# A change to a kernel

A Trainium2 kernel in Tile. Each change is traced through the code before it is run; then its result is given, and at the end why.

## The inputs

From the reference program:

~~~python
D_MODEL = 2048
BATCH = 1
SEQ = 256
DEPTH = 1
CHUNK = 64
N_MEM = 256
MIX_WIDTH = D_MODEL
CONV_CH = MIX_WIDTH // 2
CONV_WIDTH = 31
SGU_CH = MIX_WIDTH - CONV_CH
SGU_GROUPS = 8
SGU_GROUP_DIM = SGU_CH // SGU_GROUPS
GMLP_CHUNK = 128
XA_HEADS = 4
XA_HEAD_DIM = D_MODEL // XA_HEADS
D_FF = 5632
MACARON_SCALE = 0.5
RMS_EPS = 1e-6
LN_EPS = 1e-5
kernel_name = "hybrid_conformer_conv_gmlp_macaron"
_drawn_inputs = setup_inputs
def setup_inputs(seed: int = 0) -> dict:
    key = jax.random.key(seed)
    ks = jax.random.split(key, 32)
    L, D, F = DEPTH, D_MODEL, D_FF
    def nrm(k, shape, fan_in):
        return jax.random.normal(k, shape, jnp.float32) * (fan_in ** -0.5)
    def gain(k, shape):
        return 1.0 + 0.05 * jax.random.normal(k, shape, jnp.float32)
    def bias(k, shape, s=0.02):
        return s * jax.random.normal(k, shape, jnp.float32)
    return {
        "x": jax.random.normal(ks[0], (BATCH, SEQ, D), jnp.float32),
        "mem": jax.random.normal(ks[1], (BATCH, N_MEM, D), jnp.float32),
        "ffn1_norm": gain(ks[2], (L, D)),
        "ffn1_w_in": nrm(ks[3], (L, D, 2 * F), D),
        "ffn1_w_out": nrm(ks[4], (L, F, D), F),
        "mix_norm": gain(ks[5], (L, D)),
        "w_mix_in": nrm(ks[6], (L, D, 2 * CONV_CH + 2 * SGU_CH), D),
        "conv_w": nrm(ks[7], (L, CONV_WIDTH, CONV_CH), CONV_WIDTH),
        "conv_b": bias(ks[8], (L, CONV_CH)),
        "conv_ln_g": gain(ks[9], (L, CONV_CH)),
        "conv_ln_b": bias(ks[10], (L, CONV_CH)),
        "sgu_ln_g": gain(ks[11], (L, SGU_CH)),
        "sgu_ln_b": bias(ks[12], (L, SGU_CH)),
        "sgu_w": nrm(ks[13], (L, SGU_GROUPS, GMLP_CHUNK, GMLP_CHUNK), GMLP_CHUNK),
        "sgu_b": 1.0 + 0.1 * jax.random.normal(ks[14], (L, SGU_GROUPS, GMLP_CHUNK), jnp.float32),
        "out_norm_conv": gain(ks[15], (L, CONV_CH)),
        "out_norm_sgu": gain(ks[16], (L, SGU_CH)),
        "w_mix_out": nrm(ks[17], (L, MIX_WIDTH, D), MIX_WIDTH),
        "xattn_norm": gain(ks[18], (L, D)),
        "mem_norm": gain(ks[19], (L, D)),
        "w_q": nrm(ks[20], (L, D, D), D),
        "w_kv": nrm(ks[21], (L, D, 2 * D), D),
        "w_o": nrm(ks[22], (L, D, D), D),
        "ffn2_norm": gain(ks[23], (L, D)),
        "ffn2_w_in": nrm(ks[24], (L, D, 2 * F), D),
        "ffn2_w_out": nrm(ks[25], (L, F, D), F),
        "final_norm": gain(ks[26], (D,)),
    }
def setup_inputs(seed=0):
    import zlib
    import numpy as np
    out = dict(_drawn_inputs(seed))
    spreads = {}
    factors = {'conv_b': 2.772,
     'conv_ln_b': 5.714,
     'sgu_ln_g': 3.541,
     'sgu_ln_b': 8.0,
     'xattn_norm': 8.0,
     'mem_norm': 8.0,
     'ffn2_norm': 3.941}
    for name, (base, spread) in spreads.items():
        noise = np.random.default_rng([zlib.crc32(name.encode()), seed]).standard_normal(out[name].shape)
        drawn = base * np.exp(spread * noise) if base else spread * noise
        out[name] = __import__('jax').numpy.asarray(drawn.astype(out[name].dtype))
    for name, factor in factors.items():
        out[name] = (out[name] * factor).astype(out[name].dtype)
    return out
~~~

## The kernel

This version passes the check below.

~~~python
from collections import deque
from contextlib import ExitStack
import numpy as np
import concourse.bass as bass
import concourse.tile as tile
from concourse import mybir
from concourse._compat import with_exitstack
from concourse.masks import make_identity
F32 = mybir.dt.float32
F32R = mybir.dt.float32r
AF = mybir.ActivationFunctionType
ALU = mybir.AluOpType
AX = mybir.AxisListType
P = 128
D = 2048
T = 256
M = 256
F = 5632
KD = D // P
KF = F // P
CC = 1024
NCT = CC // P
TAPS = 31
PAD = TAPS - 1
HEADS = 4
HD = D // HEADS
KH = HD // P
RMS_EPS = 1e-6
LN_EPS = 1e-5
SCALE = float(HD) ** -0.5
PV_SIZES = [
    ("ffn1_norm", KD), ("mix_norm", KD), ("xattn_norm", KD), ("mem_norm", KD), ("ffn2_norm", KD),
    ("conv_b", NCT), ("conv_ln_g", NCT), ("conv_ln_b", NCT), ("out_norm_conv", NCT),
    ("out_norm_sgu", NCT), ("conv_w", NCT * TAPS),
]
PV = {}
_at = 0
for _n, _s in PV_SIZES:
    PV[_n] = (_at, _s)
    _at += _s
NPV = _at
def cuts(n, most):
    parts = -(-n // most)
    at, out = 0, []
    for i in range(parts):
        size = n // parts + (i < n % parts)
        out.append((at, size))
        at += size
    return out
@with_exitstack
def layer(ctx: ExitStack, tc: tile.TileContext, a: dict):
    nc = tc.nc
    out = a["out"]
    const = ctx.enter_context(tc.tile_pool(name="const", bufs=1))
    big = ctx.enter_context(tc.tile_pool(name="big", bufs=2))
    wraw = ctx.enter_context(tc.tile_pool(name="wraw", bufs=4))
    whl = ctx.enter_context(tc.tile_pool(name="whl", bufs=3))
    ev = ctx.enter_context(tc.tile_pool(name="ev", bufs=2))
    st = ctx.enter_context(tc.tile_pool(name="st", bufs=1))
    ps = ctx.enter_context(tc.tile_pool(name="ps", bufs=6, space=bass.MemoryType.PSUM))
    pa = ctx.enter_context(tc.tile_pool(name="pa", bufs=2, space=bass.MemoryType.PSUM))
    later = deque()
    budget = [0.0]
    newest = [None]
    def put(cost, *parts):
        later.extend((cost, p) for p in parts)
    def beside(us):
        budget[0] = min(budget[0] + us, us) if later else 0.0
        while later and budget[0] > 0:
            cost, part = later.popleft()
            with tc.issue_after(newest[0].ins):
                part()
            budget[0] -= cost
    def finish():
        while later:
            later.popleft()[1]()
    def weights(src, kk, n, hl=None):
        raw = wraw.tile([P, 1024], F32, name="raw")
        size = kk * n
        nc.sync.dma_start(out=raw[:, :size].rearrange("p (k n) -> p k n", n=n), in_=src)
        if hl is None:
            hl = whl.tile([P, 2, 1024], F32R, name="hl")
        nc.scalar.copy(out=hl[:, 0, :size], in_=raw[:, :size])
        newest[0] = nc.vector.tensor_tensor(
            out=hl[:, 1, :size], in0=raw[:, :size], in1=hl[:, 0, :size].bitcast(F32), op=ALU.subtract
        )
        v = hl[:, :, :size].rearrange("p two (k n) -> p two k n", n=n)
        return v[:, 0], v[:, 1]
    def split(hi, lo, x):
        nc.scalar.copy(out=hi, in_=x)
        nc.vector.tensor_tensor(out=lo, in0=x, in1=hi.bitcast(F32), op=ALU.subtract)
    def product(acc, w_hi, w_lo, x_hl, first, last):
        nc.tensor.matmul(acc, lhsT=w_hi, rhs=x_hl, start=first, stop=False, skip_group_check=True)
        nc.tensor.matmul(acc[:, 0], lhsT=w_lo, rhs=x_hl[:, 0], start=False, stop=last, skip_group_check=True)
    def product_joint(acc, w_hi, w_lo, x_hl, first, last):
        d = acc[:, 0]
        nc.tensor.matmul(d, lhsT=w_hi, rhs=x_hl[:, 0], start=first, stop=False, skip_group_check=True)
        nc.tensor.matmul(d, lhsT=w_hi, rhs=x_hl[:, 1], start=False, stop=False, skip_group_check=True)
        nc.tensor.matmul(d, lhsT=w_lo, rhs=x_hl[:, 0], start=False, stop=last, skip_group_check=True)
    def product_part(acc, w, k0, kk, x_hl, per, first, last, joint=False):
        hi, lo = weights(w[:, k0:k0 + kk, :], kk, P)
        for k in range(kk):
            f, l = first and k == 0, last and k == kk - 1
            (product_joint if joint else product)(acc, hi[:, k], lo[:, k], x_hl(k0 + k), f, l)
        beside(per)
    def gemm_t(w, x_hl, per=0.0, acc=None, ks=None, joint=False):
        return ahead([w], x_hl, per, [acc], ks, joint)[0]
    def ahead(ws, x_hl, per=0.0, accs=None, ks=None, joint=False, end=True):
        started = accs is not None and accs[0] is not None
        if not started:
            accs = [ps.tile([P, 2, 256], F32, name="acc") for _ in ws]
        ks = ks or cuts(ws[0].shape[1], 8)
        for i, (k0, kk) in enumerate(ks):
            for w, acc in zip(ws, accs):
                product_part(acc, w, k0, kk, x_hl, per, i == 0 and not started, end and i == len(ks) - 1, joint)
        return accs
    def gemm_n(w, x_hl, per=0.0):
        acc = [ps.tile([P, 2, 256], F32, name="acc").rearrange("p a b -> p (a b)") for _ in range(2)]
        nk = w.shape[1]
        for k0 in range(0, nk, 2):
            kk = min(2, nk - k0)
            hi, lo = weights(w[:, k0:k0 + kk, :], kk, 512)
            for k in range(kk):
                x = x_hl(k0 + k)
                for t in range(2):
                    s = slice(t * P, (t + 1) * P)
                    nc.tensor.matmul(acc[t], lhsT=x[:, 0, s], rhs=hi[:, k], start=k0 + k == 0, stop=False)
                    nc.tensor.matmul(acc[t], lhsT=x[:, 0, s], rhs=lo[:, k], start=False, stop=False)
                    nc.tensor.matmul(acc[t], lhsT=x[:, 1, s], rhs=hi[:, k], start=False, stop=k0 + k == nk - 1)
            beside(per)
        return acc
    def joined(acc, dst):
        nc.scalar.copy(out=dst, in_=acc[:, 1])
        nc.vector.tensor_tensor(out=dst, in0=dst, in1=acc[:, 0], op=ALU.add)
    ones = const.tile([P, P], F32, name="ones")
    nc.vector.memset(ones, 1.0)
    ident = const.tile([P, P], F32, name="ident")
    make_identity(nc, ident)
    pv = const.tile([P, NPV], F32, name="pv")
    xT = const.tile([P, KD, T], F32, name="xT")
    def col(name, k):
        return pv[:, PV[name][0] + k:PV[name][0] + k + 1]
    def inverse_root(dst, src, scale, eps):
        n = dst.shape[-1]
        v = st.tile([P, n], F32, name=f"rv{n}")
        t = st.tile([P, n], F32, name=f"rt{n}")
        nc.vector.tensor_scalar(out=v, in0=src, scalar1=scale, scalar2=eps, op0=ALU.mult, op1=ALU.add)
        nc.scalar.activation(out=t, in_=v, func=AF.Sqrt)
        nc.vector.reciprocal(out=dst, in_=t)
        nc.vector.tensor_tensor(out=t, in0=dst, in1=dst, op=ALU.mult)
        nc.vector.scalar_tensor_tensor(out=t, in0=t, scalar=-0.5, in1=v, op0=ALU.mult, op1=ALU.mult)
        nc.vector.scalar_tensor_tensor(out=dst, in0=t, scalar=1.5, in1=dst, op0=ALU.add, op1=ALU.mult)
    def square_into(acc, x, first):
        if first:
            nc.scalar.activation(out=acc, in_=x, func=AF.Square)
        else:
            sq = ev.tile([P, T], F32, name="sq")
            nc.scalar.activation(out=sq, in_=x, func=AF.Square)
            nc.vector.tensor_tensor(out=acc, in0=acc, in1=sq, op=ALU.add)
    def over_partitions(acc):
        tot = pa.tile([P, 2, T], F32, name="aux")
        nc.tensor.matmul(tot[:, 0], lhsT=ones, rhs=acc, start=True, stop=True)
        return tot[:, 0]
    def rms_rows(acc, n, name):
        r = st.tile([P, T], F32, name=name)
        inverse_root(r, over_partitions(acc), 1.0 / n, RMS_EPS)
        return r
    def rms_cols(acc, n, name):
        tot = pa.tile([P, 2, T], F32, name="aux")
        for t in range(2):
            nc.tensor.matmul(tot[:, 0, t:t + 1], lhsT=acc[:, t * P:(t + 1) * P], rhs=ones[:, 0:1], start=True, stop=True)
        r = st.tile([P, 2], F32, name=name)
        inverse_root(r, tot[:, 0, 0:2], 1.0 / n, RMS_EPS)
        return r
    def gained(dst, k, x, g):
        nc.scalar.activation(out=dst[:, k, 0], in_=x, func=AF.Copy, scale=g)
        nc.vector.scalar_tensor_tensor(
            out=dst[:, k, 1], in0=x, scalar=g, in1=dst[:, k, 0].bitcast(F32), op0=ALU.mult, op1=ALU.subtract
        )
    def gained_tile(norm):
        return big.tile([P, KD, 2, T], F32R, name="x_hl", tag="S")
    def residual(acc, f, scale, x_hl, norm, ss):
        for half in range(2):
            nc.vector.scalar_tensor_tensor(
                out=xT[:, f], in0=acc[:, half], scalar=scale, in1=xT[:, f], op0=ALU.mult, op1=ALU.add
            )
        gained(x_hl, f, xT[:, f], col(norm, f))
        square_into(ss, xT[:, f], f == 0)
    def swiglu_in(x_hl, root, w_in, hA, hB, first, hold, per):
        waiting = []
        r = None
        for j in range(KF):
            if j == 0:
                accs = first()
            else:
                accs = [gemm_t(w_in[j, i], lambda k: x_hl[:, k], per=per) for i in range(2)]
            waiting.append((j, accs))
            if j < hold:
                continue
            if r is None:
                r = root()
            for i, (gate, up) in waiting:
                tg = ev.tile([P, T], F32, name="tg")
                tu = ev.tile([P, T], F32, name="tu")
                joined(gate, tg)
                nc.vector.tensor_tensor(out=tg, in0=tg, in1=r, op=ALU.mult)
                nc.scalar.activation(out=tg, in_=tg, func=AF.Silu)
                joined(up, tu)
                nc.vector.tensor_tensor(out=tu, in0=tu, in1=r, op=ALU.mult)
                nc.vector.tensor_tensor(out=tu, in0=tu, in1=tg, op=ALU.mult)
                dst = hA[:, i] if i < KD else hB[:, i - KD]
                split(dst[:, 0], dst[:, 1], tu)
            waiting = []
    def h_of(hA, hB):
        return lambda k: hA[:, k] if k < KD else hB[:, k - KD]
    x_hl = gained_tile("ffn1_norm")
    ss = st.tile([P, T], F32, name="ss", bufs=2)
    def first_pair():
        accs = [ps.tile([P, 2, 256], F32, name="acc") for _ in range(2)]
        head = PV["mix_norm"][0]
        for k0 in range(0, KD, 2):
            nc.sync.dma_start(out=xT[:, k0:k0 + 2], in_=a["xT"][:, k0:k0 + 2])
            if k0 == 0:
                nc.scalar.dma_start(out=pv[:, :head], in_=a["pv"][:, :head])
            if k0 == 4:
                nc.scalar.dma_start(out=pv[:, head:], in_=a["pv"][:, head:])
            raw = wraw.tile([P, 1024], F32, name="raw")
            hl = whl.tile([P, 2, 1024], F32R, name="hl")
            nc.sync.dma_start(
                out=raw[:, :512].rearrange("p (g k n) -> p g k n", g=2, k=2),
                in_=a["ffn1_w_in"][0][:, :, k0:k0 + 2, :].rearrange("g p k n -> p g k n"),
            )
            for k in range(k0, k0 + 2):
                gained(x_hl, k, xT[:, k], col("ffn1_norm", k))
            split(hl[:, 0, :512], hl[:, 1, :512], raw[:, :512])
            w = hl[:, :, :512].rearrange("p two (g k n) -> p two g k n", g=2, k=2)
            for k in range(2):
                for g in range(2):
                    product(accs[g], w[:, 0, g, k], w[:, 1, g, k], x_hl[:, k0 + k], k0 + k == 0, k0 + k == KD - 1)
        return accs
    def x_squares(k):
        return lambda: square_into(ss, xT[:, k], k == 0)
    with tc.tile_pool(name="ffn1", bufs=1) as pool:
        hA = big.tile([P, KD, 2, T], F32R, name="hA", tag="S")
        hB = pool.tile([P, KF - KD, 2, T], F32R, name="hB")
        sm = st.tile([P, T], F32, name="sm")
        def memory_squares(c):
            def go():
                raw = wraw.tile([P, 1024], F32, name="raw")
                nc.sync.dma_start(out=raw, in_=a["memT"][:, 4 * c:4 * c + 4].rearrange("p k t -> p (k t)"))
                for k in range(4):
                    square_into(sm, raw[:, k * M:(k + 1) * M], c == 0 and k == 0)
            return go
        put(0.34, *[x_squares(k) for k in range(KD)])
        put(1.4, *[memory_squares(c) for c in range(4)])
        swiglu_in(x_hl, lambda: rms_rows(ss, D, "r_x"), a["ffn1_w_in"], hA, hB, first_pair, 1, 1.4)
        finish()
        r_m = rms_rows(sm, D, "r_m")
        r_mt = rms_cols(sm, D, "r_mt")
        x_hl = gained_tile("mix_norm")
        ss = st.tile([P, T], F32, name="ss", bufs=2)
        for f in range(KD):
            acc = gemm_t(a["ffn1_w_out"][f], h_of(hA, hB))
            residual(acc, f, 0.5, x_hl, "mix_norm", ss)
    with tc.tile_pool(name="mid", bufs=1) as mid:
        kT = mid.tile([P, KD, M], F32, name="kT")
        vv = mid.tile([P, 2, D], F32, name="vv")
        with tc.tile_pool(name="mix", bufs=1) as pool:
            wT = pool.tile([P, NCT, P], F32, name="wT")
            gb = pool.tile([P, 2, CC], F32, name="gb", tag="eight")
            bs = pool.tile([P, NCT, P], F32, name="bs")
            nc.sync.dma_start(out=wT, in_=a["sgu_wT"])
            nc.vector.memset(wT[64:128, :, 0:64], 0.0)
            nc.sync.dma_start(out=gb, in_=a["sgu_ln"].partition_broadcast(P))
            nc.sync.dma_start(out=bs, in_=a["sgu_b"].partition_broadcast(P))
            m_hl = big.tile([P, KD, 2, M], F32R, name="m_hl", tag="S")
            def memory_parts(c):
                def go():
                    raw = wraw.tile([P, 1024], F32, name="raw")
                    nc.sync.dma_start(out=raw, in_=a["memT"][:, 4 * c:4 * c + 4].rearrange("p k t -> p (k t)"))
                    for k in range(4):
                        gained(m_hl, 4 * c + k, raw[:, k * M:(k + 1) * M], col("mem_norm", 4 * c + k))
                return go
            put(1.6, *[memory_parts(c) for c in range(4)])
            y = pool.tile([P, NCT, T], F32, name="y")
            mu = st.tile([P, T], F32, name="mu")
            def tap(j, pad, i, half):
                w = col("conv_w", j * TAPS + i)
                def go():
                    if i == 0:
                        nc.vector.tensor_scalar(
                            out=y[:, j], in0=pad[:, i:i + T], scalar1=w, scalar2=col("conv_b", j),
                            op0=ALU.mult, op1=ALU.add,
                        )
                    elif i == 1:
                        nc.vector.tensor_scalar(out=half, in0=pad[:, i:i + T], scalar1=w, scalar2=None, op0=ALU.mult)
                    else:
                        d = y[:, j] if i % 2 == 0 else half
                        nc.vector.scalar_tensor_tensor(
                            out=d, in0=pad[:, i:i + T], scalar=w, in1=d, op0=ALU.mult, op1=ALU.add
                        )
                return go
            def conv_sum(j, half):
                def go():
                    nc.vector.tensor_tensor(out=y[:, j], in0=y[:, j], in1=half, op=ALU.add)
                    if j == 1:
                        nc.vector.tensor_tensor(out=mu, in0=y[:, 0], in1=y[:, 1], op=ALU.add)
                    elif j > 1:
                        nc.vector.tensor_tensor(out=mu, in0=mu, in1=y[:, j], op=ALU.add)
                return go
            for j in range(NCT):
                ws = [a["w_mix_in"][j], a["w_mix_in"][NCT + j]]
                if j == 0:
                    accs = ahead(ws, lambda k: x_hl[:, k], per=1.0, joint=True)
                    r_x = rms_rows(ss, D, "r_x")
                    r_t = rms_cols(ss, D, "r_t")
                else:
                    accs = [gemm_t(w, lambda k: x_hl[:, k], per=1.0, joint=True) for w in ws]
                tv = ev.tile([P, T], F32, name="tg")
                tg = ev.tile([P, T], F32, name="tu")
                nc.vector.tensor_tensor(out=tg, in0=accs[1][:, 0], in1=r_x, op=ALU.mult)
                nc.scalar.activation(out=tg, in_=tg, func=AF.Sigmoid)
                nc.vector.tensor_tensor(out=tv, in0=accs[0][:, 0], in1=r_x, op=ALU.mult)
                pad = pool.tile([P, PAD + T], F32, name="pad", bufs=6)
                half = pool.tile([P, T], F32, name="half", bufs=2)
                nc.gpsimd.memset(pad[:, 0:PAD], 0.0)
                nc.vector.tensor_tensor(out=pad[:, PAD:], in0=tv, in1=tg, op=ALU.mult)
                put(0.4, *[tap(j, pad, i, half) for i in range(TAPS)])
                put(0.7, conv_sum(j, half))
            c_state = {}
            def conv_mean():
                c_state["mu"] = over_partitions(mu)
            def conv_centre(j):
                def go():
                    nc.vector.scalar_tensor_tensor(
                        out=y[:, j], in0=c_state["mu"], scalar=-1.0 / CC, in1=y[:, j], op0=ALU.mult, op1=ALU.add
                    )
                    if j == 0:
                        c_state["ss"] = st.tile([P, T], F32, name="ss", bufs=2)
                    square_into(c_state["ss"], y[:, j], j == 0)
                return go
            def conv_deviation():
                c_state["r"] = st.tile([P, T], F32, name="r_c")
                inverse_root(c_state["r"], over_partitions(c_state["ss"]), 1.0 / CC, LN_EPS)
            def conv_swish(j):
                def go():
                    nc.vector.tensor_tensor(out=y[:, j], in0=y[:, j], in1=c_state["r"], op=ALU.mult)
                    nc.scalar.activation(
                        out=y[:, j], in_=y[:, j], func=AF.Silu, scale=col("conv_ln_g", j), bias=col("conv_ln_b", j)
                    )
                    if j == 0:
                        c_state["ss"] = st.tile([P, T], F32, name="ss", bufs=2)
                    square_into(c_state["ss"], y[:, j], j == 0)
                return go
            def conv_rms():
                c_state["r"] = rms_rows(c_state["ss"], CC, "r_c")
            def out_parts(j, src, norm, at, r):
                def go():
                    t = ev.tile([P, T], F32, name="tg")
                    nc.vector.scalar_tensor_tensor(
                        out=t, in0=src[:, j], scalar=col(norm, j), in1=r(), op0=ALU.mult, op1=ALU.mult
                    )
                    split(at()[:, 0], at()[:, 1], t)
                return go
            vs = pool.tile([P, 2, CC], F32, name="vs")
            for n in range(2):
                acc = gemm_n(a["w_mix_v"][n], lambda k: x_hl[:, k], per=1.35)
                for t in range(2):
                    nc.scalar.activation(
                        out=vs[:, t, n * 512:(n + 1) * 512], in_=acc[t], func=AF.Gelu, scale=r_t[:, t:t + 1]
                    )
            mv = [st.tile([P, 2], F32, name=f"mv{t}") for t in range(2)]
            def gate_stats(t):
                def go():
                    stats = st.tile([P, 2, 6], F32, name=f"stats{t}")
                    for n in range(2):
                        nc.vector.bn_stats(out=stats[:, n], in_=vs[:, t, n * 512:(n + 1) * 512])
                    nc.vector.bn_aggr(out=mv[t], in_=stats)
                    inverse_root(mv[t][:, 1:2], mv[t][:, 1:2], 1.0, LN_EPS)
                    nc.vector.tensor_scalar(
                        out=mv[t][:, 0:1], in0=mv[t][:, 0:1], scalar1=mv[t][:, 1:2], scalar2=-1.0,
                        op0=ALU.mult, op1=ALU.mult,
                    )
                return go
            def gate_norm(t, n):
                def go():
                    s = slice(n * 512, (n + 1) * 512)
                    v = vs[:, t, s]
                    nc.scalar.activation(out=v, in_=v, func=AF.Identity, scale=mv[t][:, 1:2], bias=mv[t][:, 0:1])
                    nc.vector.tensor_tensor(out=v, in0=v, in1=gb[:, 0, s], op=ALU.mult)
                    nc.vector.tensor_tensor(out=v, in0=v, in1=gb[:, 1, s], op=ALU.add)
                return go
            g_state = {}
            def gate_mix(h):
                def go():
                    if h == 0:
                        g_state["z"] = pool.tile([P, NCT, 2, P], F32, name="z", tag="eight")
                    acc = pa.tile([P, 2, T], F32, name="aux")
                    for n in range(2):
                        nc.tensor.matmul(
                            acc[:, 0, n * P:(n + 1) * P], lhsT=vs[:, n, h * P:(h + 1) * P], rhs=wT[:, h],
                            start=True, stop=True,
                        )
                    nc.vector.tensor_tensor(
                        out=g_state["z"][:, h], in0=acc[:, 0].rearrange("p (n i) -> p n i", n=2),
                        in1=bs[:, h].unsqueeze(1).broadcast_to([P, 2, P]), op=ALU.add,
                    )
                return go
            gate = [(1.4, gate_stats(t)) for t in range(2)]
            gate += [(1.2, gate_norm(t, n)) for t in range(2) for n in range(2)]
            gate += [(0.4, gate_mix(h)) for h in range(NCT)]
            later.extendleft(reversed(gate))
            put(0.0, conv_mean)
            put(0.75, *[conv_centre(j) for j in range(NCT)])
            put(3.2, conv_deviation)
            swishes = [conv_swish(j) for j in range(NCT)]
            conv_swish_0 = swishes[0]
            put(0.7, *swishes)
            put(3.2, conv_rms)
            print("Qk",len(later),sum(c for c,_ in later))
            for f in range(KD):
                acc = gemm_t(a["w_k"][f], lambda k: m_hl[:, k], per=1.3, joint=True)
                nc.scalar.copy(out=kT[:, f], in_=acc[:, 0])
            sg = st.tile([P, T], F32, name="sg")
            for j in range(NCT):
                tu = ev.tile([P, T], F32, name="tu")
                acc = gemm_t(a["w_mix_in"][2 * NCT + j], lambda k: x_hl[:, k], per=0.9, joint=True)
                nc.vector.tensor_tensor(out=tu, in0=acc[:, 0], in1=r_x, op=ALU.mult)
                nc.scalar.activation(out=tu, in_=tu, func=AF.Gelu)
                z = g_state["z"][:, j].rearrange("p n i -> p (n i)")
                nc.vector.tensor_tensor(out=z, in0=z, in1=tu, op=ALU.mult)
                square_into(sg, z, j == 0)
            y_hl = big.tile([P, KD, 2, T], F32R, name="y_hl", tag="S")
            def gate_rms():
                g_state["r"] = rms_rows(sg, CC, "r_g")
            zf = g_state["z"].rearrange("p j n i -> p j (n i)")
            at = [part for _, part in later].index(conv_swish_0)
            for i, item in enumerate([(3.2, gate_rms)] + [
                (0.75, out_parts(j, zf, "out_norm_sgu", lambda j=j: y_hl[:, NCT + j], lambda: g_state["r"]))
                for j in range(NCT)
            ]):
                later.insert(at + 2 * i, item)
            put(0.75, *[
                out_parts(j, y, "out_norm_conv", lambda j=j: y_hl[:, j], lambda: c_state["r"]) for j in range(NCT)
            ])
            print("Qv",len(later),sum(c for c,_ in later))
            for h in range(HEADS):
                acc = gemm_n(a["w_v"][h], lambda k: m_hl[:, k], per=1.6)
                for t in range(2):
                    nc.scalar.activation(
                        out=vv[:, t, h * HD:(h + 1) * HD], in_=acc[t], func=AF.Copy, scale=r_mt[:, t:t + 1]
                    )
            print("Q",len(later),sum(c for c,_ in later))
            ws = [a["w_mix_out"][f] for f in range(3)]
            accs = ahead(ws, lambda k: y_hl[:, k], per=1.3, ks=[(8, 8)], end=False)
            finish()
            x_hl = gained_tile("xattn_norm")
            ss = st.tile([P, T], F32, name="ss", bufs=2)
            for f in range(KD):
                if f < 3:
                    acc = gemm_t(a["w_mix_out"][f], lambda k: y_hl[:, k], acc=accs[f], ks=[(0, 8)])
                else:
                    acc = gemm_t(a["w_mix_out"][f], lambda k: y_hl[:, k])
                residual(acc, f, 1.0, x_hl, "xattn_norm", ss)
        with tc.tile_pool(name="attn", bufs=1) as pool:
            o_hl = big.tile([P, KD, 2, T], F32R, name="o_hl", tag="S")
            def query(q_hl, d, acc):
                t = ev.tile([P, T], F32, name="tg")
                joined(acc, t)
                split(q_hl[:, d, 0], q_hl[:, d, 1], t)
            def queries(h, between=None):
                q_hl = pool.tile([P, KH, 2, T], F32R, name="q_hl", bufs=2)
                if h == 0:
                    accs = ahead([a["w_q"][d] for d in range(2)], lambda k: x_hl[:, k])
                    for d in range(2):
                        query(q_hl, d, accs[d])
                for d in range(2 if h == 0 else 0, KH):
                    query(q_hl, d, gemm_t(a["w_q"][h * KH + d], lambda k: x_hl[:, k]))
                    if d == KH - 2 and between is not None:
                        between()
                return q_hl
            def probabilities(h, q_hl):
                k_hl = pool.tile([P, KH, 2, M], F32R, name="k_hl")
                split(k_hl[:, :, 0], k_hl[:, :, 1], kT[:, h * KH:(h + 1) * KH])
                pr = []
                for t in range(2):
                    acc = pa.tile([P, 2, M], F32, name="aux")
                    s = slice(t * P, (t + 1) * P)
                    for d in range(KH):
                        product(acc, q_hl[:, d, 0, s], q_hl[:, d, 1, s], k_hl[:, d], d == 0, d == KH - 1)
                    e = pool.tile([P, M], F32, name="e", bufs=4)
                    joined(acc, e)
                    nc.vector.tensor_tensor(out=e, in0=e, in1=r_m, op=ALU.mult)
                    mx = st.tile([P, 1], F32, name="mx", bufs=2)
                    sm = st.tile([P, 1], F32, name="sum", bufs=2)
                    nc.vector.reduce_max(out=mx, in_=e, axis=AX.X)
                    nc.vector.tensor_scalar(
                        out=mx, in0=mx, scalar1=r_t[:, t:t + 1], scalar2=-1.0, op0=ALU.mult, op1=ALU.mult
                    )
                    nc.scalar.activation(out=e, in_=e, func=AF.Exp, scale=r_t[:, t:t + 1], bias=mx, accum_out=sm)
                    nc.vector.reciprocal(out=sm, in_=sm)
                    nc.vector.tensor_scalar(out=e, in0=e, scalar1=sm, scalar2=None, op0=ALU.mult)
                    pr.append(e)
                return pr
            def turned(h, pr):
                p_hl = pool.tile([P, 2, 2, T], F32R, name="p_hl")
                for m in range(2):
                    tp = pa.tile([P, 2, T], F32, name="aux")
                    for t in range(2):
                        nc.tensor.transpose(
                            out=tp[:, 0, t * P:(t + 1) * P], in_=pr[t][:, m * P:(m + 1) * P], identity=ident
                        )
                    split(p_hl[:, m, 0], p_hl[:, m, 1], tp[:, 0])
                v_hl = pool.tile([P, 2, 2, HD], F32R, name="v_hl")
                split(v_hl[:, 0], v_hl[:, 1], vv[:, :, h * HD:(h + 1) * HD])
                return p_hl, v_hl
            def attend(h, p_hl, v_hl):
                for d in range(KH):
                    acc = ps.tile([P, 2, 256], F32, name="acc")
                    c = slice(d * P, (d + 1) * P)
                    for m in range(2):
                        product(acc, v_hl[:, 0, m, c], v_hl[:, 1, m, c], p_hl[:, m], m == 0, m == 1)
                    t = ev.tile([P, T], F32, name="tu")
                    joined(acc, t)
                    split(o_hl[:, h * KH + d, 0], o_hl[:, h * KH + d, 1], t)
            state = {}
            def turn_now(h):
                def go():
                    state["v"] = turned(h, state["p"])
                return go
            def o_of(k):
                return o_hl[:, k]
            q = queries(0)
            r_t = rms_cols(ss, D, "r_t")
            nc.vector.tensor_scalar(out=r_t, in0=r_t, scalar1=SCALE, scalar2=None, op0=ALU.mult)
            q_next = queries(1)
            state["p"] = probabilities(0, q)
            for h in range(2):
                q, q_next = q_next, queries(h + 2, turn_now(h))
                state["p"] = probabilities(h + 1, q)
                attend(h, *state["v"])
            accs = [ps.tile([P, 2, 256], F32, name="acc") for _ in range(3)]
            product_part(accs[0], a["w_o"][0], 0, 8, o_of, 0.0, True, False)
            turn_now(2)()
            product_part(accs[1], a["w_o"][1], 0, 8, o_of, 0.0, True, False)
            state["p"] = probabilities(3, q_next)
            attend(2, *state["v"])
            product_part(accs[2], a["w_o"][2], 0, 8, o_of, 0.0, True, False)
            product_part(accs[0], a["w_o"][0], 8, 4, o_of, 0.0, False, False)
            turn_now(3)()
            product_part(accs[1], a["w_o"][1], 8, 4, o_of, 0.0, False, False)
            product_part(accs[2], a["w_o"][2], 8, 4, o_of, 0.0, False, False)
            attend(3, *state["v"])
            x_hl = gained_tile("ffn2_norm")
            ss = st.tile([P, T], F32, name="ss", bufs=2)
            for f in range(KD):
                if f < 3:
                    acc = gemm_t(a["w_o"][f], o_of, acc=accs[f], ks=[(12, 4)])
                else:
                    acc = gemm_t(a["w_o"][f], o_of)
                residual(acc, f, 1.0, x_hl, "ffn2_norm", ss)
    with tc.tile_pool(name="ffn2", bufs=1) as pool:
        hA = big.tile([P, KD, 2, T], F32R, name="hA", tag="S")
        hB = pool.tile([P, KF - KD, 2, T], F32R, name="hB")
        x2 = pool.tile([P, 2, D], F32, name="x2")
        gf = pool.tile([P, D], F32, name="gf")
        nc.sync.dma_start(out=gf, in_=a["final_norm"].partition_broadcast(P))
        def turn(t, c):
            def go():
                tp = pa.tile([P, 2, T], F32, name="aux").rearrange("p a b -> p (a b)")
                for i in range(4):
                    nc.tensor.transpose(
                        out=tp[:, i * P:(i + 1) * P], in_=xT[:, 4 * c + i, t * P:(t + 1) * P], identity=ident
                    )
                nc.vector.tensor_copy(out=x2[:, t, c * 512:(c + 1) * 512], in_=tp)
            return go
        put(0.6, *[turn(t, c) for c in range(4) for t in range(2)])
        swiglu_in(
            x_hl, lambda: rms_rows(ss, D, "r_x"), a["ffn2_w_in"], hA, hB,
            lambda: ahead([a["ffn2_w_in"][0, i] for i in range(2)], lambda k: x_hl[:, k]), 0, 0.3,
        )
        finish()
        h = h_of(hA, hB)
        sums = st.tile([P, 2, 4], F32, name="sums")
        def add_up(t, s, acc, i):
            nc.vector.scalar_tensor_tensor(
                out=x2[:, t, s], in0=acc, scalar=0.5, in1=x2[:, t, s], op0=ALU.mult, op1=ALU.add
            )
            sq = pool.tile([P, 512], F32, name="sq2")
            nc.scalar.activation(
                out=sq, in_=x2[:, t, s], func=AF.Square, accum_out=sums[:, t, i:i + 1]
            )
            nc.vector.tensor_tensor(out=x2[:, t, s], in0=x2[:, t, s], in1=gf[:, s], op=ALU.mult)
        def give(t, parts):
            r = st.tile([P, 1], F32, name=f"r_f{t}")
            nc.vector.reduce_sum(out=r, in_=sums[:, t], axis=AX.X)
            inverse_root(r, r, 1.0 / D, RMS_EPS)
            for i, (at, size) in enumerate(cuts(D, D // parts)):
                s = slice(at, at + size)
                if i == parts - 1:
                    nc.scalar.activation(out=x2[:, t, s], in_=x2[:, t, s], func=AF.Copy, scale=r)
                    nc.scalar.dma_start(out=out[t * P:(t + 1) * P, s], in_=x2[:, t, s])
                else:
                    nc.vector.tensor_scalar(out=x2[:, t, s], in0=x2[:, t, s], scalar1=r, scalar2=None, op0=ALU.mult)
                    nc.sync.dma_start(out=out[t * P:(t + 1) * P, s], in_=x2[:, t, s])
        for n in range(3):
            acc = gemm_n(a["ffn2_w_out"][n], h)
            for t in range(2):
                add_up(t, slice(n * 512, (n + 1) * 512), acc[t], n)
        nc.scalar.activation(out=st.tile([P, 1], F32, name="warm"), in_=ones[:, 0:1], func=AF.Sqrt)
        w = a["ffn2_w_out"][3]
        acc = [ps.tile([P, 2, 256], F32, name="acc").rearrange("p a b -> p (a b)") for _ in range(2)]
        parts = cuts(KF, 2)
        held = big.tile([P, 4, 2, 1024], F32R, name="held", tag="S")
        kept = []
        def by_token(t, k0, hi, lo):
            for k in range(2):
                x = h(k0 + k)[:, :, t * P:(t + 1) * P]
                first, last = k0 + k == 0, k0 + k == KF - 1
                nc.tensor.matmul(acc[t], lhsT=x[:, 0], rhs=hi[:, k], start=first, stop=False)
                nc.tensor.matmul(acc[t], lhsT=x[:, 0], rhs=lo[:, k], start=False, stop=False)
                nc.tensor.matmul(acc[t], lhsT=x[:, 1], rhs=hi[:, k], start=False, stop=last)
        for i, (k0, kk) in enumerate(parts):
            left = len(parts) - i
            hi, lo = weights(w[:, k0:k0 + kk, :], kk, 512, held[:, left - 1] if left <= 4 else None)
            by_token(0, k0, hi, lo)
            if left > 4:
                by_token(1, k0, hi, lo)
            else:
                kept.append((k0, hi, lo))
        add_up(0, slice(1536, 2048), acc[0], 3)
        give(0, 2)
        for k0, hi, lo in kept:
            by_token(1, k0, hi, lo)
        add_up(1, slice(1536, 2048), acc[1], 3)
        give(1, 4)
def _by_feature(x):
    return np.ascontiguousarray(x.T.reshape(-1, P, x.shape[0]).transpose(1, 0, 2))
def _tiled(w, n):
    k, cols = w.shape
    return np.ascontiguousarray(w.reshape(k // P, P, cols // n, n).transpose(2, 1, 0, 3))
def _laid_out(v):
    g = {k: np.asarray(x) for k, x in v.items()}
    a = {"xT": _by_feature(g["x"][0]), "memT": _by_feature(g["mem"][0])}
    cols = []
    for name, size in PV_SIZES:
        x = g[name][0]
        if name == "conv_w":
            cols.append(x.reshape(TAPS, NCT, P).transpose(2, 1, 0).reshape(P, NCT * TAPS))
        else:
            cols.append(x.reshape(size, P).T)
    a["pv"] = np.ascontiguousarray(np.concatenate(cols, axis=1))
    w = g["ffn1_w_in"][0].reshape(KD, P, 2, KF, P)
    a["ffn1_w_in"] = np.ascontiguousarray(w.transpose(3, 2, 1, 0, 4))
    w = g["ffn2_w_in"][0].reshape(KD, P, 2, KF, P)
    a["ffn2_w_in"] = np.ascontiguousarray(w.transpose(3, 2, 1, 0, 4))
    a["ffn1_w_out"] = _tiled(g["ffn1_w_out"][0], P)
    a["ffn2_w_out"] = _tiled(g["ffn2_w_out"][0], 512)
    a["w_mix_in"] = _tiled(g["w_mix_in"][0][:, :3 * CC], P)
    a["w_mix_v"] = _tiled(g["w_mix_in"][0][:, 3 * CC:], 512)
    a["w_mix_out"] = _tiled(g["w_mix_out"][0], P)
    a["w_q"] = _tiled(g["w_q"][0], P)
    a["w_k"] = _tiled(g["w_kv"][0][:, :D], P)
    a["w_v"] = _tiled(g["w_kv"][0][:, D:], 512)
    a["w_o"] = _tiled(g["w_o"][0], P)
    a["sgu_wT"] = np.ascontiguousarray(g["sgu_w"][0].transpose(2, 0, 1))
    a["sgu_ln"] = np.ascontiguousarray(np.stack([g["sgu_ln_g"][0], g["sgu_ln_b"][0]]))
    a["sgu_b"] = np.ascontiguousarray(g["sgu_b"][0])
    a["final_norm"] = np.ascontiguousarray(g["final_norm"])
    return a
def kernel(**inputs):
    import concourse.bacc as bacc
    from concourse.bass_utils import run_bass_kernel_spmd
    nc = bacc.Bacc("TRN2", target_bir_lowering=False, num_devices=1, dynamic_dma_scratch_size=1024)
    arrays, aps = {}, {}
    for name, x in _laid_out(inputs).items():
        arrays[f"in_{name}"] = x
        aps[name] = nc.dram_tensor(f"in_{name}", x.shape, mybir.dt.from_np(x.dtype), kind="ExternalInput").ap()
    aps["out"] = nc.dram_tensor("out_0", (T, D), F32, kind="ExternalOutput").ap()
    with tile.TileContext(nc, schedule_with_timeline_sim=True) as tc:
        layer(tc, aps)
    r = run_bass_kernel_spmd(nc, [arrays], core_ids=[0])
    return r.results[0]["out_0"].reshape(1, T, D)
~~~

## The check

Each version is built for the chip and then run in the instruction-level simulator with its race detector on. The run must end, and the outputs must be finite and agree with the reference within bounds. A version can fail by a data race, a semaphore race, a deadlock, NaN or inf, wrong values, a read of memory that it has not written, or a refusal by the build. The simulator fills memory that was never written with NaN and refuses most reads of bytes that still belong to an earlier tile. Tile gives a tile its slot at its first write; tiles of one tag take their slots in the order in which the code first writes them, while other ready work may be reordered; a deadlock over slots is found when the kernel is built.

## Change 1, to the kernel above

~~~diff
--- before.py
+++ after.py
@@ -150,13 +150,13 @@
         nc.vector.tensor_tensor(out=t, in0=dst, in1=dst, op=ALU.mult)
         nc.vector.scalar_tensor_tensor(out=t, in0=t, scalar=-0.5, in1=v, op0=ALU.mult, op1=ALU.mult)
         nc.vector.scalar_tensor_tensor(out=dst, in0=t, scalar=1.5, in1=dst, op0=ALU.add, op1=ALU.mult)
-    def square_into(acc, x, first):
+    def square_into(acc, x, first, adder=None):
         if first:
             nc.scalar.activation(out=acc, in_=x, func=AF.Square)
         else:
             sq = ev.tile([P, T], F32, name="sq")
             nc.scalar.activation(out=sq, in_=x, func=AF.Square)
-            nc.vector.tensor_tensor(out=acc, in0=acc, in1=sq, op=ALU.add)
+            (adder or nc.vector).tensor_tensor(out=acc, in0=acc, in1=sq, op=ALU.add)
     def over_partitions(acc):
         tot = pa.tile([P, 2, T], F32, name="aux")
         nc.tensor.matmul(tot[:, 0], lhsT=ones, rhs=acc, start=True, stop=True)
@@ -239,7 +239,7 @@
                     product(accs[g], w[:, 0, g, k], w[:, 1, g, k], x_hl[:, k0 + k], k0 + k == 0, k0 + k == KD - 1)
         return accs
     def x_squares(k):
-        return lambda: square_into(ss, xT[:, k], k == 0)
+        return lambda: square_into(ss, xT[:, k], k == 0, nc.gpsimd)
     with tc.tile_pool(name="ffn1", bufs=1) as pool:
         hA = big.tile([P, KD, 2, T], F32R, name="hA", tag="S")
         hB = pool.tile([P, KF - KD, 2, T], F32R, name="hB")
@@ -269,10 +269,14 @@
             wT = pool.tile([P, NCT, P], F32, name="wT")
             gb = pool.tile([P, 2, CC], F32, name="gb", tag="eight")
             bs = pool.tile([P, NCT, P], F32, name="bs")
-            nc.sync.dma_start(out=wT, in_=a["sgu_wT"])
-            nc.vector.memset(wT[64:128, :, 0:64], 0.0)
-            nc.sync.dma_start(out=gb, in_=a["sgu_ln"].partition_broadcast(P))
-            nc.sync.dma_start(out=bs, in_=a["sgu_b"].partition_broadcast(P))
+            def load_gate(i):
+                if i == 0:
+                    nc.sync.dma_start(out=wT, in_=a["sgu_wT"])
+                    nc.gpsimd.memset(wT[64:128, :, 0:64], 0.0)
+                elif i == 1:
+                    nc.sync.dma_start(out=bs, in_=a["sgu_b"].partition_broadcast(P))
+                else:
+                    nc.sync.dma_start(out=gb[:, i - 2], in_=a["sgu_ln"][i - 2].partition_broadcast(P))
             m_hl = big.tile([P, KD, 2, M], F32R, name="m_hl", tag="S")
             def memory_parts(c):
                 def go():
@@ -281,7 +285,6 @@
                     for k in range(4):
                         gained(m_hl, 4 * c + k, raw[:, k * M:(k + 1) * M], col("mem_norm", 4 * c + k))
                 return go
-            put(1.6, *[memory_parts(c) for c in range(4)])
             y = pool.tile([P, NCT, T], F32, name="y")
             mu = st.tile([P, T], F32, name="mu")
             def tap(j, pad, i, half):
@@ -327,6 +330,9 @@
                 nc.vector.tensor_tensor(out=pad[:, PAD:], in0=tv, in1=tg, op=ALU.mult)
                 put(0.4, *[tap(j, pad, i, half) for i in range(TAPS)])
                 put(0.7, conv_sum(j, half))
+                if j < 4:
+                    load_gate(j)
+                    put(1.6, memory_parts(j))
             c_state = {}
             def conv_mean():
                 c_state["mu"] = over_partitions(mu)
~~~

### Trace

1. The diff, hunk by hunk.
   - `square_into` gains `adder=None`; the sum runs on `(adder or nc.vector)`. Buffers: `acc` and `sq` (pool `ev`).
   - `x_squares` passes `nc.gpsimd`. Buffers: `ss`, `xT`, `sq`.
   - The loads of `wT`, `gb`, `bs` and the memset of `wT[64:128, :, 0:64]` move into `load_gate(i)`. The memset goes to GpSimd, and `gb` is loaded in two halves.
   - `put(1.6, *[memory_parts(c) for c in range(4)])` disappears from before the w_mix_in loop. `m_hl` (tag "S") is written only by these parts.
   - At the end of trip j of that loop, for j < 4, `load_gate(j)` is called and `put(1.6, memory_parts(j))` queues one part.

2. The GpSimd add. Operands are `ss` and `sq`, both fp32 `[128, 256]` SBUF tiles, and no PSUM is involved. The Trainium skill says GpSimd cannot access PSUM but performs two-input elementwise work on SBUF, about twice as slowly as VectorE. Could an add be unordered with the next? Each reads and writes the same `ss` through a tile, and Tile generates the semaphores. All callers of `square_into` other than `x_squares` leave `adder` at None. The name `ss` is rebound only after `finish()`, so the late-bound lambda still sees the first tile. Closed.

3. Are all 16 squares emitted before `rms_rows(ss, D, "r_x")`? Cost is 16 × 0.34 = 5.44. At j=1 of `swiglu_in` two `gemm_t` calls make four `beside(1.4)` = 5.6, with `hold` = 1 calling `root` after them. Since 5.6 exceeds 5.44, all are popped. The costs are untouched by the diff.

4. The gate loads. `load_gate(0)` writes all of `wT` and then its corner; the same-tile overlap orders DMA before memset. `load_gate(1)` writes `bs`; trips 2 and 3 write `gb[:, 0]` and `gb[:, 1]`. Each source `a["sgu_ln"][i - 2]` is a row of 1024, broadcast to `[128, 1024]`, which matches `gb[:, i - 2]`. Readers are `gate_norm` and `gate_mix`, created after the j loop and placed by `later.extendleft(reversed(gate))`. All four calls are direct, not queued, so they precede the readers. `z` shares tag "eight" with `gb`; its first write is in `gate_mix(0)`, after all four `gate_norm` parts in queue order. Closed.

5. The memory parts. Question: does every `memory_parts(c)` run before its slice of `m_hl` is read? `memory_parts(c)` writes `m_hl[:, 4c .. 4c+3]` through `gained`. The first readers are `gemm_t(a["w_k"][f], lambda k: m_hl[:, k], per=1.3, joint=True)`. No `finish()` stands between the w_mix_in loop and this one, so the pops of `beside` decide.

6. The budget rule: `budget[0] = min(budget[0] + us, us) if later else 0.0`, then parts are popped while the budget is positive. With a nonempty queue, each call leaves the budget at or below zero, and the deficit carries over. So the total cost popped equals the sum of `us`, plus at most one part's overshoot.

7. Queue contents by trip, in order. The queue starts empty because `finish()` ended the ffn1 phase and the early `put` is gone.
   - Trip j=0 ends by adding 31 × 0.4 = 12.4, then 0.7, then `memory_parts(0)` at 1.6: total 14.7.
   - Trip j=1 adds the same, so `memory_parts(1)` ends at 29.4.
   - Trip j=2: `memory_parts(2)` ends at 44.1.
   - Trip j=3: its taps begin at 44.1, its `conv_sum` ends at 57.2, and `memory_parts(3)` covers 57.2 to 58.8.
   - Trips 4 to 7 append taps and sums behind that.

8. Pops before the w_k loop. Each w has 16 k-tiles, `cuts(16, 8)` gives `(0, 8), (8, 8)`, so two weights make four `beside(1.0)` per trip.
   - j=0: the queue is empty, so nothing is popped and the budget is 0.
   - j=1 to 7: 28 calls, 28.0. The queue grows by at least 13.1 per trip against 4 popped, so it never empties.
   - `gemm_n(a["w_mix_v"][n], ..., per=1.35)`: k0 = 0, 2, ..., 14 gives eight calls, and two n give 16 × 1.35 = 21.6.
   - Total 49.6, with an overshoot below one part.
   `memory_parts(0)`, `(1)` and `(2)` begin at 13.1, 27.8 and 42.5, so they run. `memory_parts(3)` begins at 57.2, about 7.6 beyond the point reached. It is still queued.

9. Then the gate parts go in front: 2 × 1.4 + 4 × 1.2 + 8 × 0.4 = 10.8. `memory_parts(3)` now lies behind 10.8 + about 7.6 = 18.4.

10. First trip of the w_k loop, f=0. The first part reads k = 0..7, which are written. `beside(1.3)` pops `gate_stats(0)`. The second part reads k = 8..15: tiles 8..11 came from `memory_parts(2)`, but 12..15 have no writer yet in program order. A middle check: 18.4 / 1.3 is about 14 calls, so at two calls per f the part arrives around f=7. Trips f=0 to about 6 read `m_hl[:, 12:16]` unwritten. By f=15 it is written, too late for the earlier trips.

11. Could Tile move the write ahead of the reads? Its dependencies come from access history in traced order. The later write to the same bytes becomes a write after those reads, so the order is held the wrong way round.

12. What those bytes hold. Tag "S" has two slots, first written in the order ffn1 `x_hl`, `hA`, mix `x_hl`, `m_hl`. Thus `m_hl` takes the slot of `hA`, whose `[128, 16, 2, 256]` shape is the same. Tiles 12..15 still carry bytes written as `hA`, an earlier tile, and the simulator refuses such a read. The slot is already `m_hl`'s through `memory_parts(0)`, so no slot wait is closed into a cycle.

13. The old order, for contrast: the four parts, 6.4 in all, headed the queue. Trip j=0's four calls and the next trip's popped them long before w_k. The removed `put` therefore carried the ordering.

14. Ranking. The GpSimd adds and gate loads close. The read of `m_hl[:, 12]` in the second part of w_k f=0 precedes its only writer on every schedule. Forecast: the simulator stops at a read of bytes that still belong to an earlier tile. Wrong values would be the consequence only if that read were let through.

Verdict before the run: it reads memory that it has not written, or goes out of bounds (chance of passing: 3 in 100).

### Result

The version read memory that it had not written, or went out of bounds.

~~~text
RuntimeError: Attempt to read data for sbuf tensor m_hl_6632 (id: 720) accessed memory that's potentially conflicting with
  - hA_93 (line 244, id: 12)
~~~

## Trying a fix

Step 10 found it: `m_hl_6632` (id 720) is read at its tiles 12 to 15 before `memory_parts(3)` writes them, while step 12's `hA_93` (id 12) still owns those bytes. The repair must queue that part within the 49.6 popped before w_k.

~~~diff
--- before.py
+++ after.py
@@ -333,5 +333,5 @@
                 if j < 4:
                     load_gate(j)
-                    put(1.6, memory_parts(j))
+                    put(1.6, *[memory_parts(c) for c in range(4) if min(c, 2) == j])
             c_state = {}
             def conv_mean():
~~~

Trip 2 now queues parts 2 and 3, starting at 42.5 and 44.1, both below 49.6. Trip 3 queues none. Pads have six buffers: pad 1's last tap still starts at 26.7, before the 28.0 popped when pad 7 is written, so no slot wait is added. Gate output parts end near 96.4 of 107.2 popped before their read. The remaining risk is a fault in the GpSimd adds or gate loads that the first stop hid. Chance of passing: 90 in 100.

The patched version passed the check.

The pass confirms that `memory_parts(3)`, now starting at 44.1, runs before its first read; the patched version was not run on a chip. It cures the fault and gives up only that part's wait until trip 3. The cause's "must queue that part within the 49.6" is too strong: calling `memory_parts(3)` directly in trip 3, as `load_gate` is called, would also put the write first. A `finish()` directly before the `w_k` loop would put it first too, but would empty the queue that `.index(conv_swish_0)` searches later. The try's 96.4 and 107.2 are both counted from the end of the `w_mix_v` loop. The GpSimd adds and gate loads passed together, and neither was tested alone.

## Why change 1 failed

Deciding rule, from the code: `beside` pops parts strictly from the front of `later`, for the time it is given, and no `finish()` stands between the `w_mix_in` loop and the `w_k` loop. In the passing kernel, `put(1.6, *[memory_parts(c) for c in range(4)])` placed the parts at the queue's head.

A chip would be harmed (not run): the matmuls would take `hA`'s bytes, and `kT[:, 0]` to `kT[:, 6]` would be wrong.

The trace in hindsight. The forecast of the trace was right. Step 8 decided it, and steps 9 and 10 carry it to the read.

Recounted: 14.7 per early trip, starts at 13.1, 27.8, 42.5 and 57.2, gate 10.8, about fourteen calls before the part, the old 6.4 and the squares' 5.44 against 5.6 all hold.

The result agrees with step 12's slot claim, since the message names `hA` as the earlier holder. Step 11 rests on Tile's access history in traced order; the result agrees with it.

The patched version, which keeps the GpSimd adds and the direct gate loads, passes, which agrees with steps 2 to 4 in the simulator.

To carry over. When a change moves writers within a queue drained by a time budget, add up the costs ahead of the last writer and compare them with the total budget granted before its first reader, counting parts later pushed to the front.
